# A change to a kernel

A Trainium2 kernel in raw Bass. Each change is traced through the code before it is run; then its result is given, and at the end why.

## The inputs

From the reference program:

~~~python
D_MODEL = 1024
BATCH = 1
SEQ = 256
DEPTH = 2
ROPE_THETA = 500000.0
NORM_EPS = 1e-6
QBLOCK = 128
N_BRANCH = 3
MLA_HEADS = 8
MLA_NOPE = 64
MLA_ROPE = 32
MLA_V = 64
MLA_Q_RANK = 384
MLA_KV_RANK = 256
HEAD_DIM = 64
PARTIAL_ROT_DIM = HEAD_DIM // 4
DIL_CONFIGS = ((128, 1), (512, 4), (2048, 16))
DIL_GROUPS = len(DIL_CONFIGS)
DIL_HEADS = 6
DIFF_HEADS = 4
D_FF = 2816
CONV_WIDTH = 3
GATE_COLS = N_BRANCH * D_MODEL
MLA_COLS = MLA_Q_RANK + MLA_KV_RANK + MLA_ROPE
DIL_COLS = DIL_GROUPS * 3 * DIL_HEADS * HEAD_DIM
DIFF_COLS = 3 * DIFF_HEADS * 2 * HEAD_DIM
IN_COLS = GATE_COLS + MLA_COLS + DIL_COLS + DIFF_COLS
SPLITS = [GATE_COLS, GATE_COLS + MLA_COLS, GATE_COLS + MLA_COLS + DIL_COLS]
MLA_OUT = MLA_HEADS * MLA_V
DIL_OUT = DIL_HEADS * HEAD_DIM
DIFF_OUT = DIFF_HEADS * 2 * HEAD_DIM
kernel_name = 'hybrid_mla_dilated_diff_encoder'
_drawn_inputs = setup_inputs
def setup_inputs(seed: int = 0) -> dict:
    key = jax.random.key(seed)
    ks = jax.random.split(key, 24)
    f32 = jnp.float32
    def nrm(k, shape, scale):
        return jax.random.normal(k, shape, f32) * scale
    def gain(k, n):
        return 1.0 + 0.02 * jax.random.normal(k, (DEPTH, n), f32)
    x = jax.random.normal(ks[0], (BATCH, SEQ, D_MODEL), f32)
    positions = jnp.arange(SEQ, dtype=jnp.int32)[None, :] + jax.random.randint(ks[1], (BATCH, 1), 0, 1024, dtype=jnp.int32)
    return {
        'x': x,
        'positions': positions,
        'attn_pre_norm': gain(ks[2], D_MODEL),
        'w_in': nrm(ks[3], (DEPTH, D_MODEL, IN_COLS), D_MODEL ** -0.5),
        'mla_q_norm': gain(ks[4], MLA_Q_RANK),
        'mla_w_uq': nrm(ks[5], (DEPTH, MLA_Q_RANK, MLA_HEADS * (MLA_NOPE + MLA_ROPE)), MLA_Q_RANK ** -0.5),
        'mla_kv_norm': gain(ks[6], MLA_KV_RANK),
        'mla_w_ukv': nrm(ks[7], (DEPTH, MLA_KV_RANK, MLA_HEADS * (MLA_NOPE + MLA_V)), MLA_KV_RANK ** -0.5),
        'diff_lambda': nrm(ks[8], (DEPTH, 4, HEAD_DIM), 0.1),
        'diff_subln': gain(ks[9], 2 * HEAD_DIM),
        'w_branch_mla': nrm(ks[10], (DEPTH, MLA_OUT, D_MODEL), MLA_OUT ** -0.5),
        'w_branch_dil': nrm(ks[11], (DEPTH, DIL_OUT, D_MODEL), DIL_OUT ** -0.5),
        'w_branch_diff': nrm(ks[12], (DEPTH, DIFF_OUT, D_MODEL), DIFF_OUT ** -0.5),
        'w_out': nrm(ks[13], (DEPTH, D_MODEL, D_MODEL), D_MODEL ** -0.5),
        'attn_post_norm': gain(ks[14], D_MODEL),
        'ffn_pre_norm': gain(ks[15], D_MODEL),
        'w_up': nrm(ks[16], (DEPTH, D_MODEL, 2 * D_FF), D_MODEL ** -0.5),
        'ffn_conv': nrm(ks[17], (DEPTH, CONV_WIDTH, 2 * D_FF), CONV_WIDTH ** -0.5),
        'w_down': nrm(ks[18], (DEPTH, D_FF, D_MODEL), D_FF ** -0.5),
        'ffn_post_norm': gain(ks[19], D_MODEL),
    }
def setup_inputs(seed=0):
    import zlib
    import numpy as np
    out = dict(_drawn_inputs(seed))
    spreads = {}
    factors = {'mla_q_norm': 8.0,
     'mla_kv_norm': 8.0,
     'ffn_post_norm': 3.623,
     'diff_lambda': 3.863,
     'diff_subln': 8.0}
    for name, (base, spread) in spreads.items():
        noise = np.random.default_rng([zlib.crc32(name.encode()), seed]).standard_normal(out[name].shape)
        drawn = base * np.exp(spread * noise) if base else spread * noise
        out[name] = __import__('jax').numpy.asarray(drawn.astype(out[name].dtype))
    for name, factor in factors.items():
        out[name] = (out[name] * factor).astype(out[name].dtype)
    return out
~~~

## The kernel

This version passes the check below. Parts that the changes do not touch are left out, as marked.

~~~python
from contextlib import ExitStack
import math
import numpy as np
import concourse.bass as bass
from concourse import mybir
F32 = mybir.dt.float32
F32R = mybir.dt.float32r
BF16 = mybir.dt.bfloat16
I32 = mybir.dt.int32
ALU = mybir.AluOpType
ACT = mybir.ActivationFunctionType
AX = mybir.AxisListType
P = 128
D = 1024
SEQ = 256
DEPTH = 2
NT = SEQ // P
KD = D // P
EPS = 1e-6
MLA_H, NOPE, ROPE, MLA_V = 8, 64, 32, 64
QK_M = NOPE + ROPE
# ... lines 22 to 25 left out
D_FF = 2816
FT = D_FF // P
MLA0 = 3 * D
DIL0 = MLA0 + MLA_COLS
DIFF0 = DIL0 + DIL_G * 3 * DIL_H * HD
MLA_SCALE = float(QK_M) ** -0.5
SCALE = float(HD) ** -0.5
MASKED = -(2.0 ** 100)
# ... lines 34 to 40 stand in the diff
NU = D_FF // 256
def plan_pieces():
    pieces = []
    for c in range(2):
        pieces += [("mla", c, k, 4, 336) for k in (0, 4)]
    pieces += [("diff", 0, k, 4, 512) for k in (0, 4)]
    pieces += [("diff", 1, 0, 4, 512), ("uq", 0, 0, 3, 384), ("diff", 1, 4, 4, 512), ("uq", 1, 0, 3, 384)]
    pieces += [("diff", 2, 0, 4, 512), ("ukv", 0, 0, 2, 512), ("diff", 2, 4, 4, 512), ("ukv", 1, 0, 2, 512)]
# ... lines 49 to 63 left out
PIECES = plan_pieces()
NPIECE = len(PIECES)
OUT0 = PIECES.index(("out", 0, 0, 4, 512))
UP0 = PIECES.index(("up", 0, 0, 8, 256))
# ... lines 68 to 70 left out
def staged_by(n):
    kind, c, k0, nk, _ = PIECES[n]
    if kind in ("uq", "ukv") or (k0 + nk == 8 and ((kind == "diff" and c < 2) or (kind == "dil" and c % 3 < 2))):
# ... lines 74 to 78 left out
def plan_steps():
# ... lines 80 to 129 left out
    s.append(("tp", 26))
    w()
    s.append(("tp", 27))
    w()
    s.append(("pv", 10))
    while n < PIECES.index(("out", 0, 0, 4, 512)):
        w()
# ... lines 137 to 143 stand in the diff
    return s
STEPS = plan_steps()
T_ORDER = [x for x in STEPS if x[0] in ("tq", "tp", "td")]
T_OF = {x: n for n, x in enumerate(T_ORDER)}
# ... lines 148 to 150 left out
def plan_tiles():
    tiles, first = [], {}
    for n, (kind, c, k0, nk, cols) in enumerate(PIECES):
# ... lines 154 to 157 left out
        first[n] = len(tiles)
# ... lines 159 to 162 left out
TILES, FIRST_TILE = plan_tiles()
NTILE = len(TILES)
assert NTILE % NB == 0
BY_DVE = ("bmla", "bdiff", "bdil", "out", "down")
# ... lines 167 to 174 left out
def completing_piece(m):
    kind, c = TILES[m][0:2]
    return max(n for n, x in enumerate(PIECES) if x[0] == kind and (kind == "down" or x[1] == c))
DONE_ORDER = sorted(range(NTILE), key=lambda m: (completing_piece(m), m))
def full_count(m):
    return sum(1 for x in DONE_ORDER[:DONE_ORDER.index(m) + 1] if x not in GROUP_END)
def emptied(n):
    who = "dve" if TILES[n][0] in BY_DVE else "act"
    if TILES[n][0] in ("out", "down"):
# ... lines 184 to 189 stand in the diff
          if kind in ("uq", "ukv") or (kind == "diff" and c < 2) or (kind == "dil" and c % 3 < 2)]
STAGE_OF = {n: s for s, n in enumerate(STAGED)}
# ... lines 192 to 200 stand in the diff
    out, rest = [], 2 * math.pi
    for _ in range(3):
        e = math.floor(math.log2(rest))
        q = 2.0 ** (e - 7)
        c = math.floor(rest / q) * q
        out.append(c)
# ... lines 207 to 210 left out
def build_trunk(nc, a, out):
    with ExitStack() as ctx:
        def sb(name, shape, dt=F32, scope=ctx):
            return scope.enter_context(nc.sbuf_tensor(name, shape, dt))
        def sem(name):
            return ctx.enter_context(nc.semaphore(name))
        sb("pad_512", [P, 96])
        x = sb("x_rows", [P, NT, D])
        hT_hi = sb("hT_hi", [P, KD, SEQ], F32R)
        hT_lo = sb("hT_lo", [P, KD, SEQ], F32R)
# ... lines 221 to 223 left out
        post_gain = sb("post_gain", [P, D])
        ident = sb("ident", [P, P])
# ... lines 226 to 228 left out
        par_all = sb("par_all", [P, DEPTH, NPAR])
# ... lines 230 to 232 left out
        minus_half = sb("minus_half", [P, 1])
# ... lines 234 to 236 left out
        mean_squares = sb("mean_squares", [P, 6])
        roots = sb("roots", [P, 6])
        sb("pad_512_b", [P, 32])
        with ExitStack() as one:
# ... lines 241 to 244 left out
            mla_seq = sb("mla_seq", [P, NT, 704], scope=one)
# ... lines 246 to 255 left out
        with ExitStack() as two:
# ... lines 257 to 260 left out
            merged = sb("merged", [P, NT, D], scope=two)
            sb("pad_merged", [P, 256], scope=two)
            sb("pad_two", [P, NT * DIL_G * 384 + SRING * 512], scope=two)
            xn = sb("x_normed", [P, NT, D], scope=two)
# ... lines 265 to 286 left out
        bank = [ctx.enter_context(nc.psum_tensor(f"bank{i}", [P, 512], F32)) for i in range(8)]
# ... lines 288 to 295 left out
        ss = small[:, 0:8]
# ... lines 297 to 305 left out
        raw_landed = [sem(f"raw_landed{i}") for i in range(RING)]
        hi_done, lo_done, piece_used = sem("hi_done"), sem("lo_done"), sem("piece_used")
        tile_full, tile_emptied_act, tile_emptied_dve = sem("tile_full"), sem("tile_emptied_act"), sem("tile_emptied_dve")
        roped = sem("roped")
        turn_full, turn_hi, turn_emptied = sem("turn_full"), sem("turn_hi"), sem("turn_emptied")
        t_full, t_emptied = sem("t_full"), sem("t_emptied")
        score_full, max_done, exp_done, probs_ready = sem("score_full"), sem("max_done"), sem("exp_done"), sem("probs_ready")
        o_full, o_hi, o_emptied = sem("o_full"), sem("o_hi"), sem("o_emptied")
        diff_rows, diff_hi, diff_lo = sem("diff_rows"), sem("diff_hi"), sem("diff_lo")
        squares, rstd_done = sem("squares"), sem("rstd_done")
        ffn_squares, xn_done = sem("ffn_squares"), sem("xn_done")
# ... lines 317 to 323 stand in the diff
        gelu_done, g_ready, g_hi_done, g_lo_done = sem("gelu_done"), sem("g_ready"), sem("g_hi_done"), sem("g_lo_done")
        gain_landed = sem("gain_landed")
        x_landed = sem("x_landed")
        positions_landed, parameters_landed, par_turned = sem("positions_landed"), sem("parameters_landed"), sem("par_turned")
        attn_gain_landed = sem("attn_gain_landed")
        lambda_landed = sem("lambda_landed")
        ident_ready, distance_ready, class_ready, masks_ready = sem("ident_ready"), sem("distance_ready"), sem("class_ready"), sem("masks_ready")
        angles, tables, lam_sums, lam_exps = sem("angles"), sem("tables"), sem("lam_sums"), sem("lam_exps")
        seeded = sem("seeded")
        par_ready, out_landed = sem("par_ready"), sem("out_landed")
        slot_claimed, key_claimed = sem("slot_claimed"), sem("key_claimed")
# ... lines 335 to 339 left out
        def weight_source(l, kind, c, k0, nk, cols):
            if kind in ("mla", "diff", "dil", "gate"):
                c0 = {"mla": MLA0 + 336 * c, "diff": DIFF0 + 512 * c, "dil": DIL0 + 384 * c, "gate": 512 * c}[kind]
                src = a["w_in"]
            elif kind == "uq":
                src, c0 = a["mla_w_uq"], 384 * c
            elif kind == "ukv":
                src, c0 = a["mla_w_ukv"], 512 * c
            elif kind in ("bmla", "bdil", "bdiff"):
                src, c0 = a["w_branch_" + kind[1:]], 0
            elif kind == "out":
                src, c0 = a["w_out"], 512 * c
            elif kind == "up":
                src, c0 = a["w_up"], (c % 2) * D_FF + 256 * (c // 2)
            else:
                src, c0, k0 = a["w_down"], 0, 2 * c
            view = src.rearrange("l (k p) n -> l p k n", p=P)
            return view[l, :, k0:k0 + nk, c0:c0 + cols]
        def cut(buf, n):
            nk, cols = PIECES[n][3:5]
            return buf[:, n % RING, 0:nk * cols].rearrange("p (k n) -> p k n", k=nk)
        def own_order(cols):
            return cols.rearrange("p (j r) -> p r j", r=4)
        def by_class(cols):
            return cols.rearrange("p (r j) -> p r j", r=4)
        def own_order2(cols):
            return cols.rearrange("p (c j r) -> p c r j", c=2, r=4)
        def by_class2(cols):
            return cols.rearrange("p (c r j) -> p c r j", c=2, r=4)
        def class_rows(dram):
            view = dram[0].rearrange("(j r) d -> r j d", r=4)
            return [(slice(64 * (r % 2), 64 * (r % 2) + 64), r // 2, view[r]) for r in range(4)]
        def wait_tile(eng, l, m):
            if m in GROUP_END:
# ... lines 374 to 379 stand in the diff
                    s = slice(h * 512, h * 512 + 512)
                    part, t_of, dst = class_rows(out)[2 * t + r_odd]
                    eng.wait_ge(x_ready, X_START + 8 * DEPTH - 4 + 2 * t + h + 1)
                    eng.dma_start(dst[:, s], x[part, t_of, s]).then_inc(out_landed, 16)
# ... lines 384 to 403 left out
        def _(pool):
# ... lines 405 to 415 left out
            for t in range(NT):
                for h in range(2):
# ... lines 418 to 424 left out
                    pool.drain()
            for t in range(NT):
                for g in range(2):
                    c0 = SEQ + P * g
                    nc.gpsimd.memset(mask[0:64, t, c0 + 64:c0 + 128], MASKED)
                    pool.drain()
                    nc.gpsimd.memset(mask[64:128, t, c0:c0 + 64], MASKED)
                    pool.drain()
            def rope(view, heads, first, half, t):
                step = 16 // half
                xr = view[:, :, first:first + 2 * half].rearrange("p h (s f) -> p h s f", s=2)
                shape = [P, heads, 2, half]
                c = cosT[:, t, ::step].rearrange("p (a b f) -> p a b f", a=1, b=1).broadcast_to(shape)
                s = sinT[:, t, ::step].rearrange("p (a b f) -> p a b f", a=1, b=1).broadcast_to(shape)
                n = heads * 2 * half
                ca = rope_a[:, 0:n].rearrange("p (h s f) -> p h s f", h=heads, s=2)
                sa = rope_b[:, 0:n].rearrange("p (h s f) -> p h s f", h=heads, s=2)
                nc.gpsimd.tensor_tensor(ca, xr, c, ALU.mult)
                nc.gpsimd.tensor_tensor(sa, xr, s, ALU.mult)
# ... lines 444 to 449 stand in the diff
                pool.drain()
                nc.gpsimd.tensor_tensor(half_rstd, rstd_attn, half[:].broadcast_to([P, 2]), ALU.mult).then_inc(rstd_done, 1)
                if l == 0:
                    pool.wait_ge(class_ready, 1)
                    for t in range(NT):
                        nc.gpsimd.tensor_tensor(mask[:, t, 384:512], mask[:, t, 384:512], other_class, ALU.add)
                    pool.drain().then_inc(masks_ready, 1)
# ... lines 457 to 459 left out
                for n in DONE_ORDER:
                    kind, c, _, t = TILES[n]
                    if kind == "mla" and c == 1:
                        pool.drain()
                        pool.wait_ge(tile_emptied_act, l * N_ACT + emptied(n)[1])
                        rope(mla_seq[:, t:t + 1, 640:672], 1, 0, 16, t)
                        if t == NT - 1:
                            pool.drain()
                            pool.wait_ge(latent_means, l + 1)
                            nc.gpsimd.tensor_tensor(inverse_roots[:, 0:4], mean_eps[:, 0:4], minus_half[:].broadcast_to([P, 4]), ALU.pow).then_inc(latent_roots, 1)
                    if n not in STAGE_OF:
                        continue
                    pool.drain()
# ... lines 473 to 476 left out
                    elif kind == "ukv":
                        pool.sem_inc(key_claimed, 1)
                        kr = mla_seq[:, t:t + 1, 640:672].broadcast_to([P, 4, ROPE])
                        nc.gpsimd.tensor_copy(st[:, 0:384].rearrange("p (h w) -> p h w", h=4)[:, :, NOPE:QK_M], kr).then_inc(roped, 1)
                    elif kind == "diff":
                        rope(st.rearrange("p (h w) -> p h w", h=8), 8, 0, 8, t).then_inc(roped, 1)
                    else:
# ... lines 484 to 492 stand in the diff
            act.dma_start(*gain_rows(*GAINS[0])).then_inc(attn_gain_landed, 16)
            positions = a["positions"][0, :].rearrange("(j t h) -> h j t", t=NT, h=2)
            for h in range(2):
                act.dma_start(pos_i[64 * h:64 * h + 64, :], positions[h], allow_slow_non_contiguous=True).then_inc(positions_landed, 16)
# ... lines 497 to 505 left out
            def split_hi(l, n):
                nk, cols = PIECES[n][3:5]
                act.wait_ge(raw_landed[n % RING], (l * (NPIECE // RING) + (n // RING + 1)) * 16)
                act.wait_ge(piece_used, l * NPIECE + (n + 1))
                nc.scalar.activation(w_hi[:, n % RING, 0:nk * cols], raw[:, n % RING, 0:nk * cols], ACT.Copy).then_inc(hi_done, 1)
            def empty_tile(l, n):
# ... lines 512 to 515 left out
                src = bank[n % NB]
                wait_tile(act, l, n)
                if n in STAGE_OF:
# ... lines 519 to 521 left out
                    dst = stage[:, s % SRING, :]
# ... lines 523 to 541 left out
            def empty_t(l, key):
# ... lines 543 to 546 left out
                if what == "tq":
                    kind, c, h, t = TILES[STAGED[i]]
                    rows = slice(t * P, (t + 1) * P)
                    if kind == "uq" or kind == "ukv":
                        dst = (mla_qT if kind == "uq" else mla_kT)[0:QK_M, 4 * c:4 * c + 4, rows]
                        nc.scalar.activation(dst, T_BANK[0:QK_M, :].rearrange("p (h q) -> p h q", h=4), ACT.Copy,
                                             scale=MLA_SCALE if kind == "uq" else 1.0).then_inc(t_emptied, 1)
                    elif kind == "diff":
                        dst = (diff_qT if c == 0 else diff_kT)[:, :, rows]
                        nc.scalar.activation(dst, T_BANK[:].rearrange("p (h q) -> p h q", h=4), ACT.Copy,
                                             scale=SCALE if c == 0 else 1.0).then_inc(t_emptied, 1)
                    else:
                        dst = (dil_qT if c % 3 == 0 else dil_kT)[:, :, c // 3, rows]
                        nc.scalar.activation(dst, T_BANK[:, 0:384].rearrange("p (h q) -> p h q", h=3), ACT.Copy,
                                             scale=SCALE if c % 3 == 0 else 1.0).then_inc(t_emptied, 1)
                elif what == "tp":
# ... lines 563 to 565 left out
                    else:
                        pair, qt, part = dil_place(i)
# ... lines 568 to 575 left out
                    else:
                        nc.scalar.activation(probsT[:, slot, :, qt * P:qt * P + P], T_BANK[:].rearrange("p (b q) -> p b q", b=4),
                                             ACT.Copy).then_inc(t_emptied, 1)
                else:
                    nc.scalar.activation(diff_o[:, i, :], T_BANK[:], ACT.Copy, scale=par_all[:, l, G_SUB:G_SUB + 1]).then_inc(t_emptied, 1)
                    act.wait_ge(t_emptied, BASE + l * NTB + (n + 1))
                    nc.scalar.activation(diff_oT[:, 0, :, i * P:i * P + P], diff_o[:, i, :].rearrange("p (h q) -> p h q", h=4),
                                         ACT.Copy).then_inc(diff_hi, 1)
            def empty_turn(l, what):
# ... lines 585 to 588 left out
                for b, (k0, nk) in enumerate(TURN_BANKS[what]):
                    m = TURN_BEFORE[what] + b
                    if what == "attn" and l == 0 and b == 1:
                        split_hi(l, 0)
                    if what == "attn" and l == 0 and b == 3:
                        split_hi(l, 1)
                    act.wait_ge(turn_full, l * NTURN + (m + 1))
                    src = bank[4 + b]
                    if what == "merged":
# ... lines 598 to 610 stand in the diff
                act.wait_ge(x_ready, X_START + l * 8)
                for t in range(NT):
                    last = nc.scalar.activation(xn[:, t, :], x[:, t, :], ACT.Square, scale=1.0 / 32, accum_out=ss[:, 2 * t:2 * t + 1])
                last.then_inc(squares, 1)
            def post_square(l, which, t, h):
                wait_tile(act, l, post_tile(which, t, h))
                nc.scalar.activation(xn[:, t, h * 512:h * 512 + 512], bank[post_tile(which, t, h) % NB][:], ACT.Square, scale=1.0 / 32,
                                     accum_out=ss[:, 4 + 2 * t + h:5 + 2 * t + h]).then_inc(post_squares, 1)
            def pre_square(l, t):
                for h in range(2):
# ... lines 621 to 632 stand in the diff
                for step in STEPS:
                    what = step[0]
                    if what == "pre":
                        if l:
                            split_hi(l, 1)
                        pre_attn(l)
                    elif what == "tables" and l == 0:
                        rope_tables()
                    elif what == "lambda":
                        act.dma_start(post_gain[:], a["attn_post_norm"][l, :].partition_broadcast(P)).then_inc(gain_landed, 16)
                        if l == 0:
# ... lines 644 to 659 stand in the diff
                                post_square(l, 1, t, h)
                    elif what == "latent":
                        for t in range(NT):
                            act.wait_ge(tile_emptied_act, l * N_ACT + 4)
                            nc.scalar.activation(xn[:, t, 0:Q_RANK], mla_seq[:, t, 0:Q_RANK], ACT.Square,
                                                 accum_out=ss[:, 2 * t:2 * t + 1])
                            nc.scalar.activation(xn[:, t, 512:512 + KV_RANK], mla_seq[:, t, Q_RANK:Q_RANK + KV_RANK], ACT.Square,
                                                 accum_out=ss[:, 2 * t + 1:2 * t + 2]).then_inc(lat_squares, 1)
# ... lines 668 to 695 left out
                    elif what == "w":
                        n = step[1]
                        kind, c, k0, nk, cols = PIECES[n]
# ... lines 699 to 703 left out
                        if kind == "up":
# ... lines 705 to 708 left out
                            for j in range(2):
                                ch = 22 * b + 2 * u + j
                                last = nc.scalar.activation(conv[:, u % 2, b, j * SEQ:(j + 1) * SEQ],
                                                            bank[4 + c % 4][:, j * SEQ:(j + 1) * SEQ], ACT.Copy,
                                                            scale=par_all[:, l, 44 + ch:45 + ch])
# ... lines 714 to 727 left out
        def _(dve):
# ... lines 729 to 785 left out
            def lambda_parameters():
# ... lines 787 to 790 left out
                dve.drain()
            def split_lo(l, n):
                nk, cols = PIECES[n][3:5]
                s = slice(0, nk * cols)
                dve.wait_ge(hi_done, l * NPIECE + (n + 1))
                V.tensor_tensor(w_lo[:, n % RING, s], raw[:, n % RING, s], w_hi[:, n % RING, s].bitcast(F32), ALU.subtract).then_inc(lo_done, 1)
            def empty_turn(l, what):
                for b, (k0, nk) in enumerate(TURN_BANKS[what]):
                    m = TURN_BEFORE[what] + b
                    if what == "attn" and l == 0 and b == 1:
                        split_lo(l, 0)
                    if what == "attn" and l == 0 and b == 3:
                        split_lo(l, 1)
                    dve.wait_ge(turn_hi, l * NTURN + (m + 1))
                    src = bank[4 + b]
                    if what == "merged":
                        last = V.scalar_tensor_tensor(out=hT_lo[:, k0:k0 + 2, :], in0=src[:].rearrange("p (k q) -> p k q", k=2), scalar=0.5,
# ... lines 808 to 821 stand in the diff
                    dve.wait_ge(t_full, l * NTB + (T_OF[("tp", 2 * p - 1)] + 1))
                    if p == 8:
                        dve.wait_ge(masks_ready, 1)
                for i in (2 * p, 2 * p + 1):
# ... lines 826 to 830 left out
                    else:
                        qt = dil_place(i)[1]
                        V.tensor_tensor_reduce(out=probs[:, b, :], in0=S_BANK[b][:], in1=mask[:, qt, :], scale=-1.0, scalar=3.0e38,
                                               op0=ALU.add, op1=ALU.min, accum_out=negmax[:, 2 * b:2 * b + 1]).then_inc(max_done, 1)
            def normalise(l, i):
# ... lines 836 to 839 left out
                dve.drain()
# ... lines 841 to 858 left out
            def empty_o(l, g):
# ... lines 860 to 866 left out
                else:
                    pair = g - 8
                    dve.wait_ge(o_hi, l * 7 + (5 + pair))
                    V.tensor_tensor(dil_oT[:, pair, 1, :], O_BANK[:, 0:SEQ], dil_oT[:, pair, 0, :].bitcast(F32), ALU.subtract).then_inc(o_emptied, 1)
                if 4 <= g < 8:
                    h = g - 4
                    dve.drain()
                    cols = diff_o[:, :, h * P:(h + 1) * P]
                    squares_of = head_squares[:].rearrange("p (t d) -> p t d", t=NT)
                    V.tensor_tensor(squares_of, cols, cols, ALU.mult)
                    dve.drain()
                    V.tensor_reduce(ss[:, h:8:4], squares_of, AX.X, ALU.add)
                if g == 7:
                    dve.drain()
                    V.tensor_scalar(mean_eps[:, 0:8], ss[:, 0:8], 1.0 / P, EPS, ALU.mult, ALU.add).then_inc(head_means, 1)
            def normalise_heads(l):
                dve.wait_ge(head_roots, l + 1)
                for t in range(NT):
                    rows = diff_o[:, t, :].rearrange("p (h d) -> p h d", h=4)
                    V.tensor_tensor(rows, rows, inverse_roots[:, 4 * t:4 * t + 4].rearrange("p (h o) -> p h o", o=1).broadcast_to([P, 4, P]),
                                    ALU.mult).then_inc(diff_rows, 1)
# ... lines 888 to 896 stand in the diff
                dve.wait_ge(post_squares, l * 8 + (which * 4 + (2 * t if which else t + h) + h + 1))
                V.tensor_tensor(post_scratch(which, t)[:, s], bank[m % NB][:], post_gain[:, s], ALU.mult).then_inc(tile_emptied_dve, 1)
            def post_scratch(which, t):
                return square_ffn[:] if which else merged[:, t, :]
            def post_add(l, which, t):
                j = ROOT[which, t]
                dve.drain()
                dve.wait_ge(roots_ready, l * 6 + (j + 1))
                for h in range(2):
                    s = slice(h * 512, h * 512 + 512)
                    V.scalar_tensor_tensor(out=x[:, t, s], in0=post_scratch(which, t)[:, s], scalar=roots[:, j:j + 1], in1=x[:, t, s],
                                           op0=ALU.mult, op1=ALU.add).then_inc(x_ready, 1)
            def empty_branch(l, n):
                kind = PIECES[n][0]
                f = first_of(n)
                for m in range(f, f + 4):
                    h, t = TILES[m][2:4]
                    s = slice(h * 512, h * 512 + 512)
                    g0 = {"bmla": 0, "bdil": D, "bdiff": 2 * D}[kind] + h * 512
                    wait_tile(dve, l, m)
                    if kind == "bmla":
                        V.scalar_tensor_tensor(out=merged[:, t, s], in0=gates[:, t, g0:g0 + 512], scalar=1.0, in1=bank[m % NB][:],
                                               op0=ALU.add, op1=ALU.mult).then_inc(tile_emptied_dve, 1)
# ... lines 920 to 927 left out
            for l in range(DEPTH):
                if l:
                    split_lo(l, 0)
                for step in STEPS:
# ... lines 932 to 939 left out
                    elif what == "params" and l == 0:
                        other_parameters()
                    elif what == "lambda" and l == 0:
                        lambda_sums()
# ... lines 944 to 969 stand in the diff
                        dve.wait_ge(lat_squares, l * 2 + 2)
                        V.tensor_scalar(mean_eps[:, 0:4:2], ss[:, 0:4:2], 1.0 / Q_RANK, EPS, ALU.mult, ALU.add)
                        V.tensor_scalar(mean_eps[:, 1:4:2], ss[:, 1:4:2], 1.0 / KV_RANK, EPS, ALU.mult, ALU.add)
                        dve.drain().then_inc(latent_means, 1)
                        dve.wait_ge(latent_roots, l + 1)
                        for t in range(NT):
                            for j, (c0, n) in enumerate(((0, Q_RANK), (Q_RANK, KV_RANK))):
                                last = V.tensor_scalar(mla_seq[:, t, c0:c0 + n], mla_seq[:, t, c0:c0 + n], inverse_roots[:, 2 * t + j:2 * t + j + 1], None, ALU.mult)
# ... lines 978 to 992 left out
                    elif what == "w":
                        n = step[1]
                        kind, c, k0, nk, cols = PIECES[n]
# ... lines 996 to 1003 left out
                        elif kind == "up":
                            u, b = c // 2, c % 2
                            dve.wait_ge(conv_mid, l * 2 * NU + (c + 1))
                            for j in range(2):
                                ch = 22 * b + 2 * u + j
                                o = j * SEQ
                                cv, src = conv[:, u % 2, b, :], bank[4 + c % 4]
# ... lines 1011 to 1027 left out
        def _(pe):
            PE = nc.tensor
            pe.sem_inc(piece_used, RING)
            pe.wait_ge(ident_ready, 1)
            def keep_clock(steps, into):
                for _ in range(steps):
                    PE.transpose(into, ident[:], ident[:])
# ... lines 1035 to 1052 left out
            def rows(hi, lo, k, t):
                return hi[:, k, t * P:(t + 1) * P], lo[:, k, t * P:(t + 1) * P]
            def lhs_of(kind, c, k, t):
# ... lines 1056 to 1059 left out
                if kind == "ukv":
                    return rows(latT_hi, latT_lo, 3 + k, t)
                if kind == "bmla":
                    return mla_oT[:, k, 0, t * P:(t + 1) * P], mla_oT[:, k, 1, t * P:(t + 1) * P]
                if kind == "bdiff":
                    return diff_oT[:, 0, k, t * P:(t + 1) * P], diff_oT[:, 1, k, t * P:(t + 1) * P]
                if kind == "bdil":
                    return dil_oT[:, k, 0, t * P:(t + 1) * P], dil_oT[:, k, 1, t * P:(t + 1) * P]
# ... lines 1068 to 1074 stand in the diff
                pe.wait_ge(turn_emptied, l * NTURN + (TURN_BEFORE[what] + kk // 2 + 1))
            def use_first(n):
                hi, lo = cut(w_hi, n), cut(w_lo, n)
                k0, cols = PIECES[n][2], PIECES[n][4]
                left = [(k0 + k, t) for k in range(4) for t in range(NT)]
                if n == 0:
                    pe.wait_ge(hi_done, 1)
                    for kk, t in left[0:4]:
                        wait_turned(0, "mla", 0, kk)
# ... lines 1084 to 1092 left out
                for kk, t in left:
                    wait_turned(0, "mla", 0, kk)
# ... lines 1095 to 1098 left out
            def use_piece(l, n):
# ... lines 1100 to 1102 left out
                kind, c, k0, nk, cols = PIECES[n]
# ... lines 1104 to 1106 left out
                hi, lo = cut(w_hi, n), cut(w_lo, n)
                pe.wait_ge(lo_done, l * NPIECE + (n + 1 + RING))
                if kind == "up":
                    u, b = c // 2, c % 2
                    if c >= 4:
# ... lines 1112 to 1119 stand in the diff
                    last.then_inc(piece_used, 1)
                    return
                halves = 2 if cols == 1024 else 1
                width = cols // halves
# ... lines 1124 to 1130 left out
                if kind == "bmla" or kind == "bdil":
                    pe.wait_ge(o_emptied, BASE + l * NPV + (4 if kind == "bmla" else NPV))
                if kind == "bdiff":
                    pe.wait_ge(diff_lo, l * 2 + 2)
                for m in range(f, f + NT * halves):
                    h, t = TILES[m][2:4]
                    if start:
                        if m >= NB:
                            who, count = emptied(m - NB)
# ... lines 1140 to 1145 left out
                    for part in parts:
                        hi, lo = cut(w_hi, part), cut(w_lo, part)
# ... lines 1148 to 1159 left out
            def turn(l, what):
# ... lines 1161 to 1163 left out
                else:
                    pe.wait_ge(turn_emptied, l * NTURN + before)
# ... lines 1166 to 1168 left out
                if what == "merged":
                    pe.wait_ge(o_emptied, BASE + l * NPV + NPV)
                    pe.wait_ge(t_emptied, BASE + l * NTB + NTB)
# ... lines 1172 to 1176 left out
                for b, t in order:
                    k0, nk = banks[b]
                    h = b // 2
                    if b == 0 and what in WAITS and (l or what != "attn"):
                        keep_clock(WAITS[what][t], bank[7][:, 3 * P:4 * P])
                    if b % 2 == 0:
# ... lines 1183 to 1193 stand in the diff
                    if t == NT - 1:
# ... lines 1195 to 1200 stand in the diff
                if key == ("tq", 0):
                    pe.wait_ge(turn_emptied, l * NTURN + 7)
                return t_bank(n)
            def wait_heads(l, i):
                if i < 8:
                    need = [("uq", i // 4), ("ukv", i // 4)]
# ... lines 1207 to 1211 left out
                pe.wait_ge(t_emptied, BASE + l * NTB + (last + 1))
            def scores(l, p):
# ... lines 1214 to 1235 left out
                else:
                    pair, qt = dil_place(2 * p)[0:2]
                    q = slice(qt * P, qt * P + P)
                    for g in range(DIL_G):
                        cols = slice(0, SEQ) if g == 0 else slice(P + g * P, 2 * P + g * P)
# ... lines 1241 to 1246 left out
            def products(l, g):
# ... lines 1248 to 1265 left out
                else:
                    pair = g - 8
# ... lines 1268 to 1280 left out
            for l in range(DEPTH):
                for step in STEPS:
                    what = step[0]
                    if what == "turn":
# ... lines 1285 to 1290 stand in the diff
                        scores(l, step[1])
                    elif what == "pv":
                        products(l, step[1])
                    elif what == "tq":
                        s = step[1]
                        T_BANK = wait_t(l, step)
# ... lines 1297 to 1306 left out
                    elif what == "tp":
                        i = step[1]
                        T_BANK = wait_t(l, step)
# ... lines 1310 to 1320 left out
ROOT = {key: j for j, key in enumerate(((0, 0), ("pre", 0), (0, 1), ("pre", 1), (1, 0), (1, 1)))}
def post_tile(which, t, h):
    return NTILE - 4 + 2 * t + h if which else NTILE - 8 + 2 * h + t
def first_of(n):
    kind, c = PIECES[n][0:2]
# ... lines 1326 to 1346 left out
~~~

## The check

Each version is built for the chip and then run in the instruction-level simulator with its race detector on. The run must end, and the outputs must be finite and agree with the reference within bounds. A version can fail by a data race, a semaphore race, a deadlock, NaN or inf, wrong values, a read of memory that it has not written, or a refusal by the build. The simulator fills memory that was never written with NaN and refuses most reads of bytes that still belong to an earlier tile. The race detector takes semaphore waits and drains, with what follows from them, as order. Queue order serves between TensorE's matmuls and transposes, except in the row-tile case below; on another engine it does not order a compute instruction's write after an earlier compute instruction's read, whatever the distance. It also counts as data races, when nothing orders them, two engines on one PSUM bank and 32-partition quadrant, reads included; two matmuls from different row tiles of one tiling mode into one bank and quadrant; and two Pool instructions in which different Q7 cores both read or both write the same 16 partitions, the cores being counted from each operand's start partition. A wait on an engine's compute instruction covers its earlier compute instructions. Most reads of SBUF or PSUM bytes last written under another tensor's name are refused, padding included.

## Change 1, to the kernel above

~~~diff
--- before.py
+++ after.py
@@ -34,7 +34,8 @@
 NB = 4
 X_START = 4
 BASE = 1
-WAITS = {"attn": (4, 14, 22), "ffn": (12, 24, 6)}
+WAITS = {"attn": (4, 14, 22)}
+MID_WAIT = 24
 WARM_UP = 12
 WARM_UP_LOAD = 14
 RING = 3
@@ -137,7 +138,7 @@
     s.append(("turn", "merged"))
     for _ in range(4):
         w()
-    s += [("mid",), ("turn", "ffn")]
+    s.append(("mid",))
     while n < NPIECE:
         w()
     s.append(("end",))
@@ -184,6 +185,8 @@
         while n + 1 < NTILE and TILES[n + 1][0] == TILES[n][0]:
             n += 1
     return who, sum(1 for m in DONE_ORDER[:DONE_ORDER.index(n) + 1] if (TILES[m][0] in BY_DVE) == (who == "dve"))
+def emptied_by_dve(m):
+    return sum(1 for x in DONE_ORDER[:DONE_ORDER.index(m) + 1] if TILES[x][0] in BY_DVE)
 N_DVE = sum(1 for x in TILES if x[0] in BY_DVE)
 N_ACT = NTILE - N_DVE
 STAGED = [n for n, (kind, c, h, t) in ((n, TILES[n]) for n in DONE_ORDER)
@@ -192,9 +195,12 @@
 NSTAGE = len(STAGED)
 SRING = 4
 TURN_BANKS = {"attn": [(0, 2), (2, 2), (4, 2), (6, 2)], "merged": [(0, 2), (2, 2), (4, 2), (6, 2)],
-              "ffn": [(0, 2), (2, 2), (4, 2), (6, 2)], "latent": [(0, 2), (2, 2), (4, 1)]}
+              "latent": [(0, 2), (2, 2), (4, 1)]}
 TURN_BEFORE = {"attn": 0, "latent": 4, "merged": 7, "ffn": 11}
-NTURN = 15
+NTURN = 19
+FFN_FULL = [(t, pair) for t in range(NT) for pair in range(4)]
+FFN_HI = FFN_FULL
+FFN_LO = [(0, 0), (0, 1), (1, 0), (1, 1), (0, 2), (1, 2), (0, 3), (1, 3)]
 NPAR = 3 * FT * 2 + 22 + 1
 PRE_A, PRE_F, G_Q, G_KV, G_SUB, LAM = 132, 140, 148, 151, 153, 154
 def pieces_2pi():
@@ -317,7 +323,7 @@
         lat_squares, lat_normed = sem("lat_squares"), sem("lat_normed")
         attn_means, latent_means, latent_roots = sem("attn_means"), sem("latent_means"), sem("latent_roots")
         head_means, head_roots = sem("head_means"), sem("head_roots")
-        means_ready, roots_ready = sem("means_ready"), sem("roots_ready")
+        roots_ready = sem("roots_ready")
         merged_ready = sem("merged_ready")
         post_squares, x_ready = sem("post_squares"), sem("x_ready")
         conv_mid, conv_done = sem("conv_mid"), sem("conv_done")
@@ -374,6 +380,10 @@
                 eng.wait_ge(piece_used, l * NPIECE + (RING + GROUP_END[m] + 1))
             else:
                 eng.wait_ge(tile_full, l * NFULL + full_count(m))
+        def turned_bank(t, k):
+            return bank[((0, 1, 6, 7), (2, 3, 0, 1))[t][k // 2]][:, (k % 2) * P:(k % 2 + 1) * P]
+        def tile_tokens(cols, t):
+            return cols.rearrange("p (j r) -> p j r", r=4)[:, :, 2 * t:2 * t + 2]
         def store_rows(eng, r_odd):
             for t in range(NT):
                 for h in range(2):
@@ -444,6 +454,15 @@
                 pool.drain()
                 nc.gpsimd.tensor_tensor(xr[:, :, 0, :], ca[:, :, 0, :], sa[:, :, 1, :], ALU.subtract)
                 return nc.gpsimd.tensor_tensor(xr[:, :, 1, :], ca[:, :, 1, :], sa[:, :, 0, :], ALU.add)
+            def root(l, key, squared, count, first):
+                j = ROOT[key]
+                pool.wait_ge(squared, count - 1)
+                nc.gpsimd.tensor_scalar(mean_squares[:, j:j + 1], ss[:, first:first + 1], EPS, None, ALU.add)
+                pool.wait_ge(squared, count)
+                pool.drain()
+                nc.gpsimd.tensor_tensor(mean_squares[:, j:j + 1], mean_squares[:, j:j + 1], ss[:, first + 1:first + 2], ALU.add)
+                pool.drain()
+                nc.gpsimd.tensor_tensor(roots[:, j:j + 1], mean_squares[:, j:j + 1], minus_half[:], ALU.pow).then_inc(roots_ready, 1)
             for l in range(DEPTH):
                 pool.wait_ge(attn_means, l + 1)
                 nc.gpsimd.tensor_tensor(rstd_attn, mean_eps[:, 0:2], minus_half[:].broadcast_to([P, 2]), ALU.pow)
@@ -484,9 +503,11 @@
                         rope(st[:, 0:384].rearrange("p (h w) -> p h w", h=6), 6, 0, 8, t).then_inc(roped, 1)
                 pool.wait_ge(head_means, l + 1)
                 nc.gpsimd.tensor_tensor(inverse_roots[:, 0:8], mean_eps[:, 0:8], minus_half[:].broadcast_to([P, 8]), ALU.pow).then_inc(head_roots, 1)
-                for j in range(6):
-                    pool.wait_ge(means_ready, l * 6 + (j + 1))
-                    nc.gpsimd.tensor_tensor(roots[:, j:j + 1], mean_squares[:, j:j + 1], minus_half[:], ALU.pow).then_inc(roots_ready, 1)
+                for t in range(NT):
+                    root(l, (0, t), post_squares, l * 8 + (t + 3), 4 + 2 * t)
+                    root(l, ("pre", t), ffn_squares, l * 2 * NT + (2 * t + 2), 2 * t)
+                for t in range(NT):
+                    root(l, (1, t), post_squares, l * 8 + (4 + 2 * t + 2), 4 + 2 * t)
         @block.scalar
         def _(act):
             act.sem_inc(t_emptied, BASE)
@@ -598,13 +619,17 @@
                         last = nc.scalar.activation(hT_hi[:, k0:k0 + 2, :], src[:].rearrange("p (k q) -> p k q", k=2), ACT.Copy, scale=0.5)
                     else:
                         dst = latT_hi if what == "latent" else hT_hi
-                        g0 = {"attn": PRE_A, "ffn": PRE_F, "latent": G_Q}[what]
+                        g0 = {"attn": PRE_A, "latent": G_Q}[what]
                         for k in range(nk):
-                            col, from_bank = dst[:, k0 + k, :], src[:, k * SEQ:(k + 1) * SEQ]
-                            if what == "ffn":
-                                col, from_bank = own_order(col), by_class(from_bank)
-                            last = nc.scalar.activation(col, from_bank, ACT.Copy,
+                            last = nc.scalar.activation(dst[:, k0 + k, :], src[:, k * SEQ:(k + 1) * SEQ], ACT.Copy,
                                                         scale=par_all[:, l, g0 + k0 + k:g0 + k0 + k + 1])
+                    last.then_inc(turn_hi, 1)
+            def ffn_hi(l, t, pairs):
+                for pair in pairs:
+                    act.wait_ge(turn_full, l * NTURN + (TURN_BEFORE["ffn"] + FFN_FULL.index((t, pair)) + 1))
+                    for k in (2 * pair, 2 * pair + 1):
+                        last = nc.scalar.activation(tile_tokens(hT_hi[:, k, :], t), turned_bank(t, k).rearrange("p (h j) -> p j h", h=2), ACT.Copy,
+                                                    scale=par_all[:, l, PRE_F + k:PRE_F + k + 1])
                     last.then_inc(turn_hi, 1)
             def pre_attn(l):
                 act.wait_ge(x_landed, 16 * 4)
@@ -621,12 +646,7 @@
                     act.wait_ge(x_ready, l * 8 + (X_START + 2 * t + h + 1))
                     last = nc.scalar.activation(xn[:, t, h * 512:h * 512 + 512], x[:, t, h * 512:h * 512 + 512], ACT.Square, scale=1.0 / 32,
                                                 accum_out=ss[:, 2 * t + h:2 * t + h + 1])
-                last.then_inc(ffn_squares, 1)
-            def pre_scale(l, t):
-                act.wait_ge(roots_ready, l * 6 + (ROOT["pre", t] + 1))
-                for h in range(2):
-                    s = slice(h * 512, h * 512 + 512)
-                    nc.scalar.activation(xn[:, t, s], x[:, t, s], ACT.Copy, scale=roots[:, ROOT["pre", t]:ROOT["pre", t] + 1]).then_inc(xn_done, 1)
+                    last.then_inc(ffn_squares, 1)
             for l in range(DEPTH):
                 if l:
                     split_hi(l, 0)
@@ -644,16 +664,16 @@
                             lambda_exps()
                     elif what == "turn":
                         empty_turn(l, step[1])
-                        if step[1] == "ffn":
-                            split_hi(l, UP0 + 1)
                     elif what == "mid":
                         post_square(l, 0, 0, 1)
                         pre_square(l, 0)
                         post_square(l, 0, 1, 1)
-                        pre_scale(l, 0)
+                        ffn_hi(l, 0, (0, 1))
                         pre_square(l, 1)
+                        ffn_hi(l, 0, (2, 3))
+                        ffn_hi(l, 1, range(4))
                         act.dma_start(post_gain[:], a["ffn_post_norm"][l, :].partition_broadcast(P)).then_inc(gain_landed, 16)
-                        pre_scale(l, 1)
+                        split_hi(l, UP0 + 1)
                     elif what == "end":
                         for t in range(NT):
                             for h in range(2):
@@ -808,14 +828,25 @@
                                                       in1=hT_hi[:, k0:k0 + 2, :].bitcast(F32), op0=ALU.mult, op1=ALU.subtract)
                     else:
                         hi, lo = (latT_hi, latT_lo) if what == "latent" else (hT_hi, hT_lo)
-                        g0 = {"attn": PRE_A, "ffn": PRE_F, "latent": G_Q}[what]
+                        g0 = {"attn": PRE_A, "latent": G_Q}[what]
                         for k in range(nk):
-                            lo_k, hi_k, from_bank = lo[:, k0 + k, :], hi[:, k0 + k, :].bitcast(F32), src[:, k * SEQ:(k + 1) * SEQ]
-                            if what == "ffn":
-                                lo_k, hi_k, from_bank = own_order(lo_k), own_order(hi_k), by_class(from_bank)
-                            last = V.scalar_tensor_tensor(out=lo_k, in0=from_bank, scalar=par_all[:, l, g0 + k0 + k:g0 + k0 + k + 1],
-                                                          in1=hi_k, op0=ALU.mult, op1=ALU.subtract)
+                            last = V.scalar_tensor_tensor(out=lo[:, k0 + k, :], in0=src[:, k * SEQ:(k + 1) * SEQ],
+                                                          scalar=par_all[:, l, g0 + k0 + k:g0 + k0 + k + 1],
+                                                          in1=hi[:, k0 + k, :].bitcast(F32), op0=ALU.mult, op1=ALU.subtract)
                     last.then_inc(turn_emptied, 1)
+            def ffn_lo(l, t, pair):
+                dve.wait_ge(turn_hi, l * NTURN + (TURN_BEFORE["ffn"] + FFN_HI.index((t, pair)) + 1))
+                for k in (2 * pair, 2 * pair + 1):
+                    last = V.scalar_tensor_tensor(out=tile_tokens(hT_lo[:, k, :], t), in0=turned_bank(t, k).rearrange("p (h j) -> p j h", h=2),
+                                                  scalar=par_all[:, l, PRE_F + k:PRE_F + k + 1],
+                                                  in1=tile_tokens(hT_hi[:, k, :], t).bitcast(F32), op0=ALU.mult, op1=ALU.subtract)
+                last.then_inc(turn_emptied, 1)
+            def pre_scale(l, t):
+                j = ROOT["pre", t]
+                dve.wait_ge(roots_ready, l * 6 + (j + 1))
+                for h in range(2):
+                    s = slice(h * 512, h * 512 + 512)
+                    V.tensor_scalar(xn[:, t, s], x[:, t, s], roots[:, j:j + 1], None, ALU.mult).then_inc(xn_done, 1)
             def negmax_of(l, p):
                 if p >= 8:
                     dve.wait_ge(score_full, l * 28 + (2 * p + 2))
@@ -888,9 +919,6 @@
             def pre_attn(l):
                 dve.wait_ge(squares, l + 1)
                 V.tensor_scalar(mean_eps[:, 0:2], ss[:, 0:4:2], EPS, None, ALU.add).then_inc(attn_means, 1)
-            def mean(key, first):
-                V.tensor_scalar(mean_squares[:, ROOT[key]:ROOT[key] + 1], ss[:, first:first + 1], ss[:, first + 1:first + 2], EPS,
-                                ALU.add, ALU.add).then_inc(means_ready, 1)
             def post_gained(l, which, t, h):
                 m = post_tile(which, t, h)
                 s = slice(h * 512, h * 512 + 512)
@@ -944,26 +972,25 @@
                         lambda_parameters()
                     elif what == "turn":
                         empty_turn(l, step[1])
-                        if step[1] == "ffn":
-                            split_lo(l, UP0 + 1)
                         if step[1] == "merged":
                             split_lo(l, OUT0 + 1)
                     elif what == "mid":
                         for t in range(NT):
-                            dve.wait_ge(post_squares, l * 8 + (t + 3))
-                            mean((0, t), 4 + 2 * t)
                             post_gained(l, 0, t, 1)
                             post_add(l, 0, t)
-                            dve.wait_ge(ffn_squares, l * NT + (t + 1))
-                            mean(("pre", t), 2 * t)
+                            if t == 1:
+                                ffn_lo(l, 0, 0)
+                                ffn_lo(l, 0, 1)
+                            pre_scale(l, t)
+                        for t, pair in FFN_LO[2:]:
+                            ffn_lo(l, t, pair)
+                        split_lo(l, UP0 + 1)
                     elif what == "end":
                         for t in range(NT):
                             dve.drain()
                             if t == 0:
                                 dve.wait_ge(gain_landed, (l * 2 + 2) * 16)
                             post_gained(l, 1, t, 0)
-                            dve.wait_ge(post_squares, l * 8 + (4 + 2 * t + 2))
-                            mean((1, t), 4 + 2 * t)
                             post_gained(l, 1, t, 1)
                             post_add(l, 1, t)
                     elif what == "latent":
@@ -1068,7 +1095,7 @@
                 u = c
                 return g_hi[:, u % 2, k * SEQ + t * P:k * SEQ + t * P + P], g_lo[:, u % 2, k * SEQ + t * P:k * SEQ + t * P + P]
             def wait_turned(l, kind, c, k):
-                what = {"mla": "attn", "uq": "latent", "ukv": "latent", "out": "merged", "up": "ffn"}.get(kind)
+                what = {"mla": "attn", "uq": "latent", "ukv": "latent", "out": "merged"}.get(kind)
                 if what is None or c != 0:
                     return
                 kk = k + 3 if kind == "ukv" else k
@@ -1112,8 +1139,9 @@
                         pe.wait_ge(conv_done, BASE + l * 2 * NU + (c - 3))
                     for j in range(2):
                         for k in range(8):
-                            if j == 0:
-                                wait_turned(l, kind, c, k)
+                            if c == 0 and j == 0 and k % 2 == 0:
+                                last_of = max(FFN_LO.index((t, k // 2)) for t in range(NT))
+                                pe.wait_ge(turn_emptied, l * NTURN + (TURN_BEFORE["ffn"] + last_of + 1))
                             last = passes(bank[4 + c % 4][:, j * SEQ:(j + 1) * SEQ],
                                           (hi[:, k, j * P:(j + 1) * P], lo[:, k, j * P:(j + 1) * P]),
                                           hT_hi[:, k, :], hT_lo[:, k, :], k == 0, k == 7)
@@ -1183,11 +1211,9 @@
                         if what == "attn":
                             pe.wait_ge(x_landed, 16 * 4)
                             pe.wait_ge(x_ready, l * 8 + (2 * t + h + 1))
-                        elif what == "ffn":
-                            pe.wait_ge(xn_done, l * 4 + (2 * t + h + 1))
                         elif what == "merged":
                             pe.wait_ge(merged_ready, l * 4 + (2 * h + t + 1))
-                    rows = {"latent": mla_seq, "merged": merged, "attn": x, "ffn": xn}[what]
+                    rows = {"latent": mla_seq, "merged": merged, "attn": x}[what]
                     for k in range(nk):
                         last = PE.transpose(bank[4 + b][:, k * SEQ + t * P:k * SEQ + t * P + P],
                                             rows[:, t, (k0 + k) * P:(k0 + k + 1) * P], ident[:])
@@ -1195,6 +1221,16 @@
                         last.then_inc(turn_full, 1)
                 if what in WAITS and (l or what != "attn"):
                     keep_clock(WAITS[what][NT], bank[3][:, 0:P])
+            def turn_ffn(l, t):
+                pe.wait_ge(tile_emptied_dve, BASE + l * N_DVE + emptied_by_dve(post_tile(0, 1, t)))
+                for k in range(KD):
+                    if k % 4 == 0:
+                        pe.wait_ge(xn_done, l * 4 + (2 * t + k // 4 + 1))
+                    if t == 1 and k in (4, 6):
+                        pe.wait_ge(turn_emptied, l * NTURN + (TURN_BEFORE["ffn"] + FFN_LO.index((0, k // 2 - 2)) + 1))
+                    last = PE.transpose(turned_bank(t, k), xn[:, t, k * P:(k + 1) * P], ident[:])
+                    if k % 2 == 1:
+                        last.then_inc(turn_full, 1)
             def wait_t(l, key):
                 n = T_OF[key]
                 pe.wait_ge(t_emptied, BASE + l * NTB + (max(n - 1, 0) if n < N_EARLY else n))
@@ -1285,6 +1321,10 @@
                         turn(l, step[1])
                     elif what == "params" and l == 0:
                         turn_parameters()
+                    elif what == "mid":
+                        turn_ffn(l, 0)
+                        keep_clock(MID_WAIT, bank[5][:, 0:P])
+                        turn_ffn(l, 1)
                     elif what == "w":
                         use_piece(l, step[1])
                     elif what == "score":
~~~

### Trace

1. Hunks in order.
- `WAITS` loses "ffn"; `MID_WAIT = 24` is new.
- `STEPS` loses ("turn","ffn").
- `emptied_by_dve` is new.
- `NTURN` goes from 15 to 19; `FFN_FULL`, `FFN_HI`, `FFN_LO` have 8 entries each.
- `means_ready` is removed.
- `turned_bank` uses banks 0,1,6,7 for t=0 and 2,3,0,1 for t=1; `tile_tokens` is a strided view.
- Pool `root` touches `ss`, `mean_squares`, `roots`, `roots_ready`.
- ACT `ffn_hi` reads the banks, writes `hT_hi`, raises `turn_hi`.
- `ffn_squares` rises per half; `pre_scale` leaves ACT.
- DVE gains `ffn_lo` (`hT_lo`, `turn_emptied`) and `pre_scale` (`xn`, `xn_done`), and loses `mean` with its waits.
- PE: new "up" wait, `turn_ffn`, `keep_clock` into bank 5.

2. Counts. 11 + 8 = 19 for `turn_full`, `turn_hi` and `turn_emptied`. `ffn_squares` gets 4 per layer; Pool waits for 4l+1, +2, +3, +4. `xn_done` stays 4, `roots_ready` 6, in the order of `ROOT`. All agree.

3. Layout. `class_rows` puts token 4j+2t+h on partition 64h+j of tile t. The transposed block has columns (h j), read as "p j h" [P,64,2]; `tile_tokens` gives columns 4j+2t+h in that shape. Gain index `PRE_F + k` is unchanged. Both views step elements within the row only, and `ffn_lo` has one PSUM input.

4. Deadlock? Layer 0 by hand.
- ACT post_square(0,0,1) makes `post_squares` 3; Pool root (0,0) gives roots 1.
- DVE post_gained(0,0,1), post_add(0) give `x_ready` 5, 6.
- ACT pre_square(0), Pool gives roots 2, DVE pre_scale(0) gives `xn_done` 2.
- PE turn_ffn(0) needs tile `post_tile(0,1,0)` = NTILE-7 emptied; it is the h=0 tile, emptied before "mid". `turn_full` reaches 15.
- ACT post_square(0,1,1), ffn_hi pairs 0,1 (`turn_hi` 13), then pre_square(1) needs `x_ready` 7, 8; DVE post_add(1) needs roots 3, which needs `post_squares` 4, already met.
- DVE ffn_lo(0,0),(0,1) give `turn_emptied` 13; pre_scale(1) needs roots 4, from pre_square(1).
- turn_ffn(1) runs; the remaining ffn_lo need `turn_hi` 16, 17, 14, 18, 15, 19.
No cycle appears.

5. Are the banks free for the transposes? Out tiles: NTILE-8 (t0,h0) bank 0, -7 (t1,h0) bank 1, -6 (t0,h1) bank 2, -5 (t1,h1) bank 3.
- t=0, banks 0,1: the wait covers DVE's read of tile -7, and post_gained waits on `post_squares`, so ACT's reads are covered. Banks 6,7 were last read in the merged turn, which `wait_turned` for "out" covers.
- t=1, banks 2,3: the wait is on tile -5. Banks 0,1 at k=4, 6 wait `turn_emptied` 12, 13, which follow `turn_hi`.
- Bank 5 for `keep_clock` is covered as 6,7 are.
- ACT reads bank b after both transposes into it; DVE reads it after `turn_hi` of that pair.
- "up" c=0 waits 14, 15, 17, 19, so every ffn_lo precedes later matmuls into banks 6,7 and 0 to 3.
`emptied_by_dve` assumes DVE empties -8, -7, -6, -5 in that order; the line `which * 4 + (t + h) + h + 1` matches 2h+t.

6. `hT_hi` and `hT_lo` overwritten under the out matmuls? ffn_hi(0, pair 0) waits on a transpose issued after all out matmuls on PE, and a wait covers earlier instructions of that engine. That closes both.

7. `xn[:,t]`, now written by DVE. ACT's Square writes into it in post_square and pre_square; DVE waits on roots "pre", which follows `ffn_squares` count and so those ACT writes. post_square(0,1,1) writes `xn[:,1]`, apart from tile 0. Later ACT writes: post_square(l,1,t,h) waits on a down tile of PE, after the transposes that read `xn`. Ordered.

8. Pool's read-after-write in `root`. The first `tensor_scalar` waits count-1: for (0,0) that is 2, covering `ss[4]` (post_square t0,h0 is number 1); count 3 covers `ss[5]`. For (0,1): 3 covers `ss[6]` (number 2), 4 covers `ss[7]`. For (1,t): 5,6 and 7,8 match `ss[4..7]`. Drains separate the three instructions.

9. Does ACT overwrite `ss` before Pool has read it?
- `ss[0:2]` by pre_square(0): earlier readers are DVE's head means, before post_add on the same chain; unchanged.
- `ss[4:8]` at "end": Pool's reads in (0,t) precede roots 1 and 3, then post_add, `xn_done`, PE, down tiles, ACT. Covered.
- Next layer, pre_attn writes `ss[0]`, `ss[2]` after `x_ready` of post_add(1,1), which follows roots 6, covering all Pool reads.
- Out tiles of the next layer write `ss[4]`, `ss[6]` after that same wait.

10. `mean_squares[j]` and `roots[j]` rewritten in layer 1. Pool's pow read of `mean_squares[j]` in layer 0 is followed by drains. DVE's reads of `roots` precede `attn_means` for layer 1, which Pool waits on.

11. Neighbouring Pool instructions. The pow of one root is followed, with no drain, by the next root's `tensor_scalar` on column j+1; all operands start at partition 0, so each core keeps its own partitions and the bytes differ. The waits also chain for roots 1 to 2.

12. Removed waits.
- DVE's `post_squares` waits: post_gained keeps its own: (0,t,1) waits t+3; (1,t,1) waits 4+2t+2. Same values.
- `post_gain` DMA at "mid": it overwrites what post_gained(0,1,1) reads. ACT waited `x_ready` 8 in pre_square(1), from post_add(1), which follows that read and a `dve.drain()`.
- `square_ffn` is still drained at each t.
- `turn("ffn")` waited `turn_emptied` for the merged turn; step 5 covers it. Lines 1161 to 1163, 1166 to 1168 and 1172 to 1176 are left out.

13. DVE pre_scale reads `x[:,t]`, which DVE wrote in post_add(t). Roots "pre" follows ACT's pre_square, which waited on that `x_ready`. The later write post_add(1,t) follows a `dve.drain()`. The next-layer ACT write to `hT_hi`, which ffn_lo reads, follows waits on later DVE instructions.

14. `split_hi(UP0+1)` and `split_lo` keep their place before the up pieces. `split_hi` waits `piece_used` UP0+2, seeded with 3, so piece UP0-2, an out piece, done before "mid".

15. Values: mean = (ss0 + EPS) + ss1, the old sum in another order. Pool touches SBUF only; no buffer is added.

16. Weighing. No cycle, no unordered pair and no layout error follows from the printed lines. The riskiest new access is the reuse of banks 0,1 at t=1, closed by `pe.wait_ge(turn_emptied, ... FFN_LO.index((0, k // 2 - 2)) + 1)`. The version is expected to pass.

Verdict before the run: it passes the check (chance of passing: 80 in 100).

### Result

The version passed the check. It also gave the right result on a Trainium2 chip.

## Why change 1 passed

A near version failed with a data race:

~~~text
PsumBankConflict: PSUM bank conflict (core 0): Activation READ(bank2) and the earlier DVE READ(bank2) both use PSUM bank 2, partitions 0-31, and nothing orders them: the earlier instruction is DVE instruction #286 and engine Activation is only synchronized with DVE instructions through #282.
Prior Instruction I-3286 : DVE TensorTensor wait:S[tile_full]>=35 out=[dt.float32@merged_set+512:[[2048, 128], [1, 512]]] in=[dt.float32@bank2_set:[[512, 128], [1, 512]], dt.float32@post_gain_set+512:[[1024, 128], [1, 512]]] op=AluOpType.mult  update:S[tile_emptied_dve]++1
[cut]
~~~

From that version to this one:

~~~diff
--- before.py
+++ after.py
@@ -920,13 +920,9 @@
                 dve.wait_ge(squares, l + 1)
                 V.tensor_scalar(mean_eps[:, 0:2], ss[:, 0:4:2], EPS, None, ALU.add).then_inc(attn_means, 1)
-            def gained(which, t, h):
+            def post_gained(l, which, t, h):
                 m = post_tile(which, t, h)
                 s = slice(h * 512, h * 512 + 512)
-                return V.tensor_tensor(post_scratch(which, t)[:, s], bank[m % NB][:], post_gain[:, s], ALU.mult)
-            def squares_of_half(l, which, t, h):
                 dve.wait_ge(post_squares, l * 8 + (which * 4 + (2 * t if which else t + h) + h + 1))
-            def post_gained(l, which, t, h):
-                squares_of_half(l, which, t, h)
-                gained(which, t, h).then_inc(tile_emptied_dve, 1)
+                V.tensor_tensor(post_scratch(which, t)[:, s], bank[m % NB][:], post_gain[:, s], ALU.mult).then_inc(tile_emptied_dve, 1)
             def post_scratch(which, t):
                 return square_ffn[:] if which else merged[:, t, :]
@@ -981,6 +977,5 @@
                     elif what == "mid":
                         for t in range(NT):
-                            wait_tile(dve, l, post_tile(0, t, 1))
-                            gained(0, t, 1).then_inc(tile_emptied_dve, 1)
+                            post_gained(l, 0, t, 1)
                             post_add(l, 0, t)
                             if t == 1:
@@ -997,6 +992,5 @@
                                 dve.wait_ge(gain_landed, (l * 2 + 2) * 16)
                             post_gained(l, 1, t, 0)
-                            wait_tile(dve, l, post_tile(1, t, 1))
-                            gained(1, t, 1).then_inc(tile_emptied_dve, 1)
+                            post_gained(l, 1, t, 1)
                             post_add(l, 1, t)
                     elif what == "latent":
~~~

The tightest place is the h=1 "out" tile in "mid": tile NTILE-6 sits in bank 2, and both ACT (`post_square(l, 0, 0, 1)`) and DVE (`post_gained(l, 0, 0, 1)`) read it. The Trainium skill's "PSUM — Partial Sum Buffer" states that two engines on one bank and quadrant collide, reads against reads included; the message applies the same rule. The change removes `dve.wait_ge(post_squares, l * 8 + (t + 3))` together with `mean`, but `post_gained` keeps its own wait, `which * 4 + (2 * t if which else t + h) + h + 1`. For which=0, h=1 this is t+3, and for which=1, h=1 it is 4+2t+2, the values of the removed waits. DVE therefore reads the bank only after ACT's Square has finished.

The near version put `wait_tile(dve, l, post_tile(0, t, 1))` before `gained(0, t, 1)`, so both engines waited only for PE. I-3286 shows this: `wait:S[tile_full]>=35`, in `bank2_set` and `post_gain_set+512`, out `merged_set+512`, which is t=0, h=1. The ACT read is likely `post_square(l, 0, 0, 1)`; the message is cut before naming it. The same swap in "end" was not reached.

The trace in hindsight. The forecast was right. Step 12 decided it: the removed `post_squares` waits are repeated inside `post_gained` at t+3 and 4+2t+2; step 5 applied that wait to the bank reuse by `turn_ffn`. Steps 5 and 8 took the order of the h=0 tiles from the wait formula, since the lines that square and empty them are left out. Step 5 also assumed that the left-out "out" path calls `wait_turned` for banks 5, 6 and 7, and step 12 noted the unseen part of `turn`. The pass in the race detector settles these; the chip run confirms the values from step 3's layout.

To carry over. When a change deletes a DVE step along with its semaphore waits, check whether a deleted wait also kept DVE and ACT from reading one PSUM bank together. A wait on PE's fill alone orders neither reader after the other.
